# A change to a kernel

A Trainium2 kernel in raw Bass. Each change is traced through the code before it is run; then its result is given, and at the end why.

## The inputs

From the reference program:

~~~python
D_MODEL = 2048
BATCH = 1
SEQ = 256
DEPTH = 2
N_MIXERS = 2
N_POOL_LAYERS = (DEPTH + 1) // 2
N_ATTN_LAYERS = DEPTH // 2
EPS = 1e-6
POOL_WINDOWS = (2, 4, 8, 16)
N_POOL_GROUPS = 4
POOL_GROUP_DIM = D_MODEL // N_POOL_GROUPS
POOL_IN = 2 * D_MODEL
N_HEADS = 16
HEAD_DIM = D_MODEL // N_HEADS
ATTN_WIDTH = N_HEADS * HEAD_DIM
ROT_DIM = HEAD_DIM // 4
IDX_HEADS = 16
IDX_DIM = 64
IDX_ROT = IDX_DIM // 4
ROPE_THETA = 500000.0
TOP_K_MAX = 256
Q_BLOCK = 128
ATTN_SPLITS = (ATTN_WIDTH, 2 * ATTN_WIDTH, 3 * ATTN_WIDTH, 4 * ATTN_WIDTH,
               4 * ATTN_WIDTH + IDX_HEADS * IDX_DIM,
               4 * ATTN_WIDTH + IDX_HEADS * IDX_DIM + IDX_DIM)
ATTN_IN = 4 * ATTN_WIDTH + IDX_HEADS * IDX_DIM + IDX_DIM + IDX_HEADS
DEPTH_2 = 1
M_HEADS = 4
M_HEAD_DIM = 256
M_WIDTH = M_HEADS * M_HEAD_DIM
M_CHUNK = 128
CONV_WIDTH = 4
A_HEADS = 8
A_HEAD_DIM = 128
A_WIDTH = A_HEADS * A_HEAD_DIM
MOBA_BLOCK = 256
MOBA_TOPK = 3
ROPE_THETA_2 = 10000.0
D_FF = 4 * D_MODEL
def setup_inputs(seed=0):
    out = dict(first_inputs(seed))
    for name, value in second_inputs(seed + 1).items():
        if name != "x":
            out[name + "_2"] = value
    return out
def setup_inputs(seed=0):
    import zlib
    import numpy as np
    out = dict(_drawn_inputs(seed))
    spreads = {}
    factors = {'norm_g': 4.995, 'conv_b_2': 8.0, 'i_bias_2': 64.0}
    for name, (base, spread) in spreads.items():
        noise = np.random.default_rng([zlib.crc32(name.encode()), seed]).standard_normal(out[name].shape)
        drawn = base * np.exp(spread * noise) if base else spread * noise
        out[name] = __import__('jax').numpy.asarray(drawn.astype(out[name].dtype))
    for name, factor in factors.items():
        out[name] = (out[name] * factor).astype(out[name].dtype)
    return out
~~~

## The kernel

This version passes the check below. Parts that the changes do not touch are left out, as marked.

~~~python
from contextlib import ExitStack, contextmanager
import concourse.bass as bass
import numpy as np
from concourse import mybir
F32 = mybir.dt.float32
F32R = mybir.dt.float32r
I32 = mybir.dt.int32
ALU = mybir.AluOpType
ACT = mybir.ActivationFunctionType
P = 128
S = 256
NT = S // P
D = 2048
KC = D // P
NBLK = 512
KPC = 2
CPB = KC // KPC
RAW = 8
SPL = 4
AHEAD = 3
EPS = 1e-6
HD = 128
CAUS = P + S
# ... lines 24 to 34 left out
C_ID, C_TRI, C_CUM, C_ONE, C_FRQ = 0, 128, 512, 640, 768
FRQ1, FRQI, FRQ2 = 16, 8, 64
C_ALL = C_FRQ + FRQ1 + FRQI + FRQ2
PHASES = {}
def _plan():
# ... lines 40 to 45 left out
    ):
        PHASES[name] = (b, a, blocks)
# ... lines 48 to 53 stand in the diff
    for name, jobs, split in (
        ("norm0", 4, True), ("pool_v", 4, True), ("group", 4, True), ("norm1", 4, True), ("idx_q", 2, False),
# ... lines 56 to 59 left out
        JOBS[name], SPLITS[name] = n, s
# ... lines 61 to 71 left out
class Chain:
    def __init__(self, eng, sem):
        self.eng, self.sem, self.n, self.off = eng, sem, 0, 0
# ... lines 75 to 79 left out
    def loop(self, first, last, per):
        start = self.n
        with self.eng.Fori(first, last) as b:
            self.off = (b - first) * per if per else 0
            yield b
        assert self.n - start == per, f"{self.n - start} steps, not {per}"
        self.n, self.off = start + per * (last - first), 0
# ... lines 87 to 93 stand in the diff
        def sem(name):
            return ctx.enter_context(nc.semaphore(name))
# ... lines 96 to 100 left out
        XA, XB = (xa_hi, xa_lo), (xb_hi, xb_lo)
        T = sb("T", [P, 4, 2 * D])
        stage = sb("stage", [P, NT, NBLK])
        tmp = sb("tmp", [P, 4, S])
        wide = sb("wide", [P, D])
        probs_t = sb("probs_t", [P, 2, CAUS])
# ... lines 107 to 113 stand in the diff
        csil = sb("csil", [P, KC])
        scl = sb("scl", [P, 2, KC])
# ... lines 116 to 126 left out
        ps = ctx.enter_context(nc.psum_tensor("ps", [P, 8, 512], F32))
        ident, tri, cum = con[:, C_ID:C_ID + P], con[:, C_TRI:C_TRI + CAUS], con[:, C_CUM:C_CUM + P]
        ones, freqs = con[:, C_ONE:C_ONE + P], con[:, C_FRQ:C_ALL]
        def tok(i, cols=D, at=0):
            return T[:, i, at:at + NT * cols].rearrange("p (t n) -> p t n", t=NT)
        def feat(i, n=KC):
            return T[:, i, 0:n * S].rearrange("p (f t) -> p f t", t=S)
        T0, T1, T2, T3 = (tok(i) for i in range(4))
# ... lines 135 to 144 stand in the diff
        probs = tmp[:].rearrange("p f t -> p (f t)")[:, 0:2 * CAUS].rearrange("p (b n) -> p b n", b=2)
# ... lines 146 to 152 left out
        C_, G0, G1, PSC, MIXP, FFNP, CVB, MLN = (vec1[:, 16 * i:16 * i + 16] for i in range(8))
        def job_bank(n):
            return n % 2 * 2 + 4 if isinstance(n, int) else 4
        landed = [sem(f"landed{i}") for i in range(RAW)]
        hi_ready, lo_ready, w_used = sem("hi_ready"), sem("lo_ready"), sem("w_used")
        acc_free = sem("acc_free")
# ... lines 159 to 172 stand in the diff
        sc_ready, relu_ready, sc_used = sem("sc_ready"), sem("relu_ready"), sem("sc_used")
        lg_ready, masked, exp_ready = sem("lg_ready"), sem("masked"), sem("exp_ready")
        pt_ready, pt_copied, pv_ready, o_done = sem("pt_ready"), sem("pt_copied"), sem("pv_ready"), sem("o_done")
        conv_in, conv_done = sem("conv_in"), sem("conv_done")
# ... lines 177 to 192 left out
        up = plain(w_up_2[0], 0)
        SOURCES = {
            "pool_v": plain(pool_w_in[0], 0), "pool_gate": plain(pool_w_in[0], D), "group": src_group,
            "pool_out": plain(pool_w_out[0], 0), "idx_q": plain(attn_w_in[0], IDX_COL),
            "idx_kw": narrow(attn_w_in[0], IDX_COL + 1024, 80), "qk": plain(attn_w_in[0], 0),
            "v": plain(attn_w_in[0], 2 * D), "gate": plain(attn_w_in[0], 3 * D), "attn_out": plain(attn_w_out[0], 0),
            "m_qk": plain(w_in_2[0], 0), "m_v": plain(w_in_2[0], 2048), "m_o": plain(w_in_2[0], 3072),
# ... lines 200 to 203 left out
        FB, FA, _ = PHASES["ffn"]
# ... lines 205 to 223 stand in the diff
                (0, 64, 16, norm_mix_pre_2[0]), (0, 80, 16, norm_ffn_pre_2[0]), (0, 96, 16, conv_b_2[0]),
                (0, 112, 8, mlstm_norm_2[0]), (1, 0, 16, conv_w_2[0, 0]), (1, 16, 16, conv_w_2[0, 1]),
                (1, 32, 16, conv_w_2[0, 2]), (1, 48, 16, conv_w_2[0, 3]),
            ):
                sp.dma_start(stage[row:row + n, v, 0:P], src.rearrange("(r n) -> r n", n=P)).then_inc(vec_landed, 16)
            with nc.allow_non_contiguous_dma(reason="a position to a partition"):
                for i, pos in enumerate((positions, positions_2)):
# ... lines 231 to 259 stand in the diff
                load_phase(name)
# ... lines 261 to 265 left out
                load_phase(name)
# ... lines 267 to 279 stand in the diff
            with sp.Fori(0, 3) as i:
# ... lines 281 to 288 left out
            sp.wait_ge(out_stored, 16 * NT)
        @block.gpsimd
        def _(pool):
            def tokens(dram):
# ... lines 293 to 306 stand in the diff
            pool.wait_ge(combined, 8)
            widen(final_g.rearrange("(a n) -> a n", a=1))
            pool.wait_ge(res_done, 1)
            pool.dma_start(tokens(resid[1]), T0[:]).then_inc(res_stored, 16)
# ... lines 311 to 318 left out
        def _(act):
# ... lines 320 to 329 left out
            def split(n, s, X, g, src):
                act.wait_ge(tp_evac, n + 1)
                nc.scalar.copy(X[0][:, bass.ds(g * 4, 4), :], src).then_inc(xh_ready, 1)
            def blk(B, hooks=None, last=False):
                for o in range(AHEAD, CPB if last else CPB + AHEAD):
# ... lines 335 to 347 stand in the diff
            def splits(name, X):
# ... lines 349 to 360 left out
            act.wait_ge(vec_done, 1)
# ... lines 362 to 379 stand in the diff
                hi(0, o)
            def pool_v(b, B, A):
                act.wait_ge(tp_ready, b + JOBS["pool_v"])
# ... lines 383 to 388 stand in the diff
            for o in range(AHEAD, CPB + AHEAD):
# ... lines 390 to 399 left out
                def each(b, B, A):
                    act.wait_ge(tp_ready, job)
                    act.wait_ge(combined, b + COMBINED[name])
                    evac(stage[:], A, B * CPB + CPB)
# ... lines 404 to 408 left out
            def to_stage(name, norm=None, cols=NBLK):
                def each(b, B, A):
                    act.wait_ge(tp_ready, b + JOBS[name])
                    if norm:
                        act.wait_ge(x_ready, SPLITS[norm] + 4)
                    evac(stage[:, :, 0:cols], A, B * CPB + CPB, cols=cols)
                return each
# ... lines 416 to 418 left out
            for h in range(IDX_HEADS):
# ... lines 420 to 422 left out
                nc.scalar.activation(probs[:, h % 2, :], ps[:, 4 + h % 4, 0:CAUS], ACT.Relu).then_inc(relu_ready, 1)
            phase("qk", to_stage("qk"))
# ... lines 425 to 430 stand in the diff
                if i >= 2 or h >= DSA_HEADS:
                    act.wait_ge(pv_ready, h - 1)
                nc.scalar.copy(probs_t[:, i % 2, :], ps[:, 6 + i % 2, 0:CAUS]).then_inc(pt_copied, 1)
# ... lines 434 to 455 left out
            def conv_silu(b):
# ... lines 457 to 463 stand in the diff
            blk(B0)
            act.wait_ge(tp_ready, JOBS["m_qk"] + 4)
# ... lines 466 to 495 left out
            def branch(b, first=False):
                B, A = b + B0, b * 2 + A0
# ... lines 498 to 517 left out
            def up(e, half, B, A, after=None):
                for h in range(2):
                    def mid():
                        split(e * 2 + (J + h - 1), e * 2 + (X0 + h - 1), XB, (2 * half + h - 1) % 4, tmp[:])
                    blk(B + h, {6: mid} if h == 1 or after == "up" else None)
                    act.wait_ge(tp_ready, e * 2 + (J + h))
                    if after == "norm":
                        act.wait_ge(x_ready, X0)
                    elif after is None:
                        act.wait_ge(combined, e * 4 + (C0 - 4))
                    evac(stage[:], A + h, (B + h) * CPB + CPB, ACT.Relu)
# ... lines 529 to 553 left out
        def _(dve):
            step = Chain(dve, dve_step)
            tt, ts, stt = nc.vector.tensor_tensor, nc.vector.tensor_scalar, nc.vector.scalar_tensor_tensor
            def lo(B, o):
# ... lines 558 to 578 stand in the diff
            def leave(n, dst, scale=None, shift=None, bank=None):
                dve.wait_ge(tp_ready, n + 1)
                p0 = job_bank(n) if bank is None else bank
                src = ps[:, p0:p0 + 2, :].rearrange("p b (f t) -> p (b f) t", t=S)
# ... lines 583 to 595 left out
                def out(b):
                    leave(b + JOBS[name], tmp[:], None if scale is None else scale[:, bass.ds(b * 4, 4)])
# ... lines 598 to 612 left out
            def norm_jobs(name, X, scale, shift=None):
                bufs = (tmp[:], stage_f)
                for g in range(5):
                    if g < 4:
                        leave(JOBS[name] + g, bufs[g % 2], scale[:, 4 * g:4 * g + 4],
# ... lines 618 to 639 stand in the diff
            ang, turns = (tmp[:].rearrange("p f t -> p (f t)")[:, k * 512:k * 512 + NT * 88]
# ... lines 641 to 653 left out
            dve.sem_inc(sin_in, 1)
            dve.wait_ge(vec_tp, 1)
            step(nc.vector.tensor_copy(vec1[:, 0:120], ps[:, 4, 0:120]))
# ... lines 657 to 694 stand in the diff
                lo(B0, o)
# ... lines 696 to 703 left out
            for g in (2, 3):
                out(g)
                low(g)
# ... lines 707 to 733 stand in the diff
            dve.wait_ge(tp_ready, n + 1)
            nc.vector.tensor_copy(ki_t, ps[:, 4 + n % 2 * 2, 0:S]).then_inc(tp_evac, 1)
            step(nc.vector.tensor_copy(score, tri))
            for h in range(IDX_HEADS):
# ... lines 738 to 741 left out
                dve.sem_inc(sc_used, 1)
            def carry():
# ... lines 744 to 750 stand in the diff
                    carry()
                    step(nc.vector.match_replace(score[:, a:z], best[:, t, :], score[:, a:z], TAKEN))
# ... lines 753 to 759 stand in the diff
            phase("v")
            phase("gate")
            def attention(h0, e0, heads, name, g0, mask, gate):
                for i in range(heads + 4):
# ... lines 764 to 778 left out
                    if 2 <= i < heads + 2:
# ... lines 780 to 791 left out
                        dve.sem_inc(o_done, 1)
# ... lines 793 to 822 stand in the diff
            blk(B0)
            dve.wait_ge(acc_free, A0 + 1)
# ... lines 825 to 882 left out
            for n in range(2):
# ... lines 884 to 891 left out
                dve.sem_inc(staged, 1)
                leave(JOBS["mlstm"] + n, x_tmp, MLN[:, 4 * n:4 * n + 4], bank=2)
# ... lines 894 to 904 stand in the diff
            phase("g_a")
            B0, A0, n = PHASES["branch"]
            out, low = outs("branch", XB)
            def branch(b, first=False):
                B, A = b + B0, b * 2 + A0
# ... lines 910 to 925 left out
            out(3)
# ... lines 927 to 933 stand in the diff
                step(tt(T3[:, t, :], T3[:, t, :], T2[:, t, :], ALU.add))
            dve.sem_inc(res_done, 1)
# ... lines 936 to 940 left out
            def up(e, half, B, A, after=None):
                for h in range(2):
                    hooks = None
                    if h == 1 or after == "up":
                        j, g = e * 2 + (h - 1), (2 * half + h - 1) % 4
                        hooks = {5: lambda: leave(j + J, tmp[:]), 6: lambda: low_part(j + X0, XB, g, tmp[:])}
                    blk(B + h, hooks)
                    dve.wait_ge(acc_free, A + (h + 1))
                    tt(stage[:], stage[:], stage[:], ALU.mult).then_inc(staged, 1)
# ... lines 950 to 966 left out
            with step.loop(0, 3, 0) as i:
                up(i * 2 + 2, 0, i * 8 + (FB + 6), i * 12 + (FA + 8))
                dn(i * 2 + 1, 1, i * 8 + (FB + 8), i * 12 + (FA + 10))
                up(i * 2 + 3, 1, i * 8 + (FB + 10), i * 12 + (FA + 14))
# ... lines 971 to 977 stand in the diff
        @block.tensor
        def _(pe):
            mm = nc.tensor.matmul
# ... lines 981 to 992 left out
            def blk(B, A, X, free, mid=None, cols=NBLK):
                if free:
                    pe.wait_ge(acc_free, A - 1)
                for j in range(CPB):
                    chunk(B, j, X, KPC * j, A, j == 0, j == CPB - 1, cols)
                    if j == 3 and mid:
                        mid()
            def phase(name, X, job=None, cols=NBLK):
                B0, A0, n = PHASES[name]
                blk(B0, A0, X, A0 >= 2, cols=cols)
                if n > 1:
                    if A0 < 2:
                        blk(1 + B0, 1 + A0, X, False, (lambda: job(0)) if job else None)
                    with pe.Fori(2 if A0 < 2 else 1, n) as b:
                        blk(b + B0, b + A0, X, True, (lambda: job(b - 1)) if job else None)
                if job:
                    job(n - 1)
            def job(n, src, ready, value, bank=None):
                pe.wait_ge(ready, value)
                if bank is not None or not isinstance(n, int):
                    pe.wait_ge(tp_evac, n)
                elif n >= 2:
                    pe.wait_ge(tp_evac, n - 1)
                p0 = job_bank(n) if bank is None else bank
                for f in range(4):
                    for t in range(NT):
                        at = f % 2 * S + t * P
                        ins = nc.tensor.transpose(ps[:, p0 + f // 2, at:at + P], src[:, t, f * P:(f + 1) * P], ident)
                ins.then_inc(tp_ready, 1)
            def stage_job(name):
                return lambda b: job(b + JOBS[name], stage, staged, b + (STAGED[name] + 1))
            def norm_jobs(name, i, src):
                for g in range(4):
                    job(JOBS[name] + g, src[:, :, g * NBLK:(g + 1) * NBLK], xn_ready, i + 1)
            pe.wait_ge(vec_landed, 16 * 12)
            pe.wait_ge(in_landed, 16 * 5)
# ... lines 1029 to 1048 stand in the diff
                pe.wait_ge(acc_free, b + (PHASES["pool_v"][1] + 1))
                pe.wait_ge(tp_evac, n)
                p0 = job_bank(n)
                for f in range(4):
                    for u in range(NT):
                        ins = mm(ps[:, p0 + f // 2, f % 2 * S:f % 2 * S + S],
                                 stage[:, u, f * P:(f + 1) * P], amat[:, bass.ds(b, 1), u, :].rearrange("p a t -> p (a t)"),
# ... lines 1056 to 1065 stand in the diff
            for j in range(CPB):
                if j % 2 == 0:
                    pe.wait_ge(acc_free, A0 + j // 2 - 1)
                chunk(B0, j, XB, KPC * j, A0 + j // 2, j % 2 == 0, j % 2 == 1)
                if j in (5, 7):
                    group_job((j - 5) // 2)
            group_job(2)
# ... lines 1073 to 1078 stand in the diff
            phase("idx_kw", XB, cols=80)
            n = JOBS["idx_kw"]
# ... lines 1081 to 1086 left out
            for h in range(IDX_HEADS):
                if h >= 4:
                    pe.wait_ge(relu_ready, h - 3)
                rows = slice(h % 2 * 64, h % 2 * 64 + 64)
                for t, (a, z) in enumerate(((0, P), (P, CAUS))):
                    ins = mm(ps[:, 4 + h % 4, a:z], qi_t[rows, h // 2, t * P:(t + 1) * P], ki_t[rows, 0:z - a],
                             start=True, stop=True)
                ins.then_inc(sc_ready, 1)
# ... lines 1095 to 1100 stand in the diff
                    if i < heads:
                        h = h0 + i
# ... lines 1103 to 1177 left out
            def branch(b, first=False):
                for half in range(2):
                    A = b * 2 + (A0 + half)
# ... lines 1181 to 1195 left out
            def up(e, B, A, after=None):
                for h in range(2):
                    blk(B + h, A + h, XA, True, (lambda: ffn_job(e * 2 + (h - 1))) if h == 1 or after == "up" else None)
# ... lines 1199 to 1231 left out
    col = C_FRQ
    for theta, width, half in ((500000.0, 32, FRQ1), (500000.0, 16, FRQI), (10000.0, 128, FRQ2)):
# ... lines 1234 to 1243 left out
def kernel(**inputs):
# ... lines 1245 to 1247 left out
    arrays, args = {}, {}
    for name in _INS:
        a = np.ascontiguousarray(inputs[name])
        arrays[f"in_{name}"] = a
        args[name] = nc.dram_tensor(f"in_{name}", a.shape, mybir.dt.from_np(a.dtype), kind="ExternalInput").ap()
# ... lines 1253 to 1259 stand in the diff
    r = run_bass_kernel_spmd(nc, [arrays], core_ids=[0])
    return r.results[0]["out"]
~~~

## The check

Each version is built for the chip and then run in the instruction-level simulator with its race detector on. The run must end, and the outputs must be finite and agree with the reference within bounds. A version can fail by a data race, a semaphore race, a deadlock, NaN or inf, wrong values, a read of memory that it has not written, or a refusal by the build. The simulator fills memory that was never written with NaN and refuses most reads of bytes that still belong to an earlier tile.

## Change 1, to the kernel above

~~~diff
--- before.py
+++ after.py
@@ -48,6 +48,8 @@
         b, a = b + blocks, a + accs
     return b
 N_BLOCKS = _plan()
+RIDERS = {"pool_v": 2, "pool_gate": 3, "pool_out": 4, "v": 5}
+RIDE = {u: 2 * KC + 2 * KC * (u - 2) for u in RIDERS.values()}
 JOBS, SPLITS = {}, {}
 def _jobs():
     n = s = 0
@@ -87,7 +89,7 @@
 def build(nc, x, c, positions, norm_g, mod_w, mod_b, pool_w_in, pool_w_grp, pool_scale, pool_w_out, attn_w_in,
           attn_w_out, final_g, positions_2, norm_mix_pre_2, w_in_2, conv_w_2, conv_b_2, i_bias_2, f_bias_2,
           mlstm_norm_2, w_branch_m_2, w_branch_a_2, w_out_2, norm_mix_post_2, norm_ffn_pre_2, w_up_2, w_down_2,
-          norm_ffn_post_2, consts, windows, mod_rows, resid, out):
+          norm_ffn_post_2, consts, windows, gate_row, resid, out):
     with ExitStack() as ctx:
         def sb(name, shape, dt=F32):
             return ctx.enter_context(nc.sbuf_tensor(name, shape, dt))
@@ -107,7 +109,7 @@
         con = sb("con", [P, C_ALL])
         pick = sb("pick", [P, CAUS])
         vec1, vec2 = sb("vec1", [P, P]), sb("vec2", [P, P])
-        vec3 = sb("vec3", [P, 64])
+        vec3 = sb("vec3", [P, 2 * KC])
         rot = sb("rot", [P, 2, NT, FRQ1 + FRQI + FRQ2])
         posi = sb("posi", [P, 2, NT], I32)
         posf = sb("posf", [P, 2, NT])
@@ -135,10 +137,12 @@
         qk_t = T[:, 0:2, :].rearrange("p a (f t) -> p (a f) t", t=S)
         amat = T[:, 2, 0:4 * NT * S].rearrange("p (g u t) -> p g u t", g=4, u=NT)
         mod_raw = T[:, 1:3, :].rearrange("p a (s n) -> p (a s) n", n=D)
-        mod_acc = T[:, 3, :].rearrange("p (a n) -> p a n", a=2)
+        sum_first = T[:, 3, :].rearrange("p (a n) -> p a n", a=2)
+        mod_acc = [sum_first[:, 0], sum_first[:, 1], T[:, 0, 0:D], T[:, 0, D:2 * D], T[:, 0, 0:D], wide[:]]
+        ride_raw = T[:, 3, :].rearrange("p (s n) -> p s n", s=4)
         qi_t = feat(3, 8)
         ki_t = T[:, 3, 2048:2048 + S]
-        score = T[:, 3, 2560:2560 + CAUS]
+        score = probs_t[:, 0, :]
         m_v, m_o = T1[:, :, 0:1024], T1[:, :, 1024:2048]
         m_num = T[:, 2, 0:2048].rearrange("p (h t n) -> p h t n", h=M_HEADS, t=NT)
         a_v = tok(3, 1024)
@@ -159,14 +163,15 @@
         staged, combined = sem("staged"), sem("combined")
         tp_ready, tp_evac, xh_ready, x_ready = sem("tp_ready"), sem("tp_evac"), sem("xh_ready"), sem("x_ready")
         dve_step, act_step = sem("dve_step"), sem("act_step")
-        in_landed, vec_landed, amat_landed = sem("in_landed"), sem("vec_landed"), sem("amat_landed")
+        in_landed, x_landed, vec_landed, amat_landed = sem("in_landed"), sem("x_landed"), sem("vec_landed"), sem("amat_landed")
         vec_tp, vec_done = sem("vec_tp"), sem("vec_done")
         csil_ready, sin_in, rot_ready = sem("csil_ready"), sem("sin_in"), sem("rot_ready")
         mod_landed = [sem(f"mod_landed{i}") for i in range(4)]
+        ride_landed = [sem(f"ride_landed{i}") for i in range(4)]
         mod_used, acc_zero, bias_landed = sem("mod_used"), sem("acc_zero"), sem("bias_landed")
-        mod_sum, row_ready, row_stored = sem("mod_sum"), sem("row_ready"), sem("row_stored")
-        rows_back, sq_done, ms_ready, root_ready, xn_ready = (
-            sem("rows_back"), sem("sq_done"), sem("ms_ready"), sem("root_ready"), sem("xn_ready"))
+        mod_sum, sum_taken, row_ready, row_stored = sem("mod_sum"), sem("sum_taken"), sem("row_ready"), sem("row_stored")
+        sq_done, ms_ready, root_ready, xn_ready = (
+            sem("sq_done"), sem("ms_ready"), sem("root_ready"), sem("xn_ready"))
         wide_landed, wide_used = sem("wide_landed"), sem("wide_used")
         res_landed, res_stored, res_done = sem("res_landed"), sem("res_stored"), sem("res_done")
         scl_ready, picked = sem("scl_ready"), sem("picked")
@@ -205,19 +210,23 @@
         block = ctx.enter_context(nc.Block())
         @block.sync
         def _(sp):
-            def load(src, name_b, b, j, B, first=False, cols=NBLK):
+            def load(src, b, j, B, first=False, cols=NBLK):
                 if not first:
                     sp.wait_ge(lo_ready, B * CPB + (j + 1 - RAW))
                 sp.dma_start(raw[:, j, :, 0:cols], src(b, j)).then_inc(landed[j], 16)
             def load_phase(name, cols=NBLK):
                 B0, _, n = PHASES[name]
-                src = SOURCES[name]
+                src, u = SOURCES[name], RIDERS.get(name)
                 for j in range(CPB):
-                    load(src, name, 0, j, B0, first=B0 == 0, cols=cols)
+                    load(src, 0, j, B0, first=B0 == 0, cols=cols)
+                    if u:
+                        ride(u, 0, j, first=u == 2 and j < 4)
                 if n > 1:
                     with sp.Fori(1, n) as b:
                         for j in range(CPB):
-                            load(src, name, b, j, b + B0, cols=cols)
+                            load(src, b, j, b + B0, cols=cols)
+                            if u:
+                                ride(u, b, j)
             sp.dma_start(con[:], consts).then_inc(in_landed, 16)
             for v, row, n, src in (
                 (0, 0, 16, c[0]), (0, 16, 16, norm_g[0]), (0, 32, 16, norm_g[1]), (0, 48, 16, pool_scale[0]),
@@ -231,29 +240,21 @@
                     sp.dma_start(posi[:, i, :], pos[0].rearrange("(t p) -> p t", p=P)).then_inc(in_landed, 16)
             for i, bias in enumerate((i_bias_2, f_bias_2)):
                 sp.dma_start(ifb[:, 4 * i:4 * i + 4], bias[0:1, :].to_broadcast([P, 4])).then_inc(in_landed, 16)
-            mw = mod_w.rearrange("i (k p) (u n) -> p i u k n", p=P, n=D)
-            mb = mod_b.rearrange("i (u n) -> (i u) n", n=D)
-            def third(u, first=False):
-                sp.wait_ge(acc_zero, u + 1)
-                sp.dma_start(mod_acc[0:1, bass.ds(u % 2, 1), :], mb[bass.ds(u, 1), :].unsqueeze(1)
-                             ).then_inc(bias_landed, 16)
+            sp.dma_start(T0[:], x[0].rearrange("(t p) n -> p t n", p=P)).then_inc(x_landed, 16)
+            mws = [mod_w[i].rearrange("(k p) (u n) -> p u k n", p=P, n=D) for i in range(2)]
+            for u in range(2):
                 for k in range(KC):
-                    if not (first and k < 4):
-                        sp.wait_ge(mod_used, u * KC + (k - 3))
-                    sp.dma_start(mod_raw[:, k % 4:k % 4 + 1, :], mw[:, bass.ds(u // 3, 1), bass.ds(u % 3, 1), k, :]
-                                 .rearrange("p a b n -> p (a b) n")).then_inc(mod_landed[k % 4], 16)
-            third(0, first=True)
-            with sp.Fori(1, 6) as u:
-                third(u)
-            sp.dma_start(T0[:], x[0].rearrange("(t p) n -> p t n", p=P)).then_inc(in_landed, 16)
-            for i in range(2):
-                for u in range(2):
-                    sp.wait_ge(row_stored, 16 * 6)
-                    row = 32 * i + 16 * u
-                    sp.dma_start(stage[row:row + 16, 0, 128:256], mod_rows[3 * i + u].rearrange("(r n) -> r n", n=P)
-                                 ).then_inc(rows_back, 16)
-            sp.wait_ge(mod_used, 6 * KC)
-            sp.dma_start(amat[:], windows).then_inc(amat_landed, 16)
+                    if u or k >= 4:
+                        sp.wait_ge(mod_used, u * KC + k - 3)
+                    sp.dma_start(mod_raw[:, k % 4, :], mws[0][:, u, k, :]).then_inc(mod_landed[k % 4], 16)
+            def ride(u, b, j, first=False):
+                if not first:
+                    sp.wait_ge(mod_used, b * CPB + (RIDE[u] + j - 3))
+                sp.dma_start(ride_raw[:, j % 4:j % 4 + 1, :],
+                             mws[u // 3][:, u % 3, bass.ds(b * 4 + j // 2, 1), j % 2 * 1024:j % 2 * 1024 + 1024]
+                             ).then_inc(ride_landed[j % 4], 16)
+            sp.wait_ge(xn_ready, 1)
+            sp.wait_ge(scl_ready, 1)
             load_phase("pool_v")
             load_phase("pool_gate")
             for name in ("group", "pool_out", "idx_q"):
@@ -267,13 +268,13 @@
             def ffn_up(e, B, first=False):
                 for h in range(2):
                     for j in range(CPB):
-                        load(lambda b, j: up(e * 2 + h, j), "", 0, j, B + h)
+                        load(lambda b, j: up(e * 2 + h, j), 0, j, B + h)
             def ffn_down(e, B):
                 for h in range(2):
                     for j in range(CPB):
                         load(lambda b, j: down[:, bass.ds(e, 1), KPC * (j % 4):KPC * (j % 4) + KPC,
                                                NBLK * (2 * h + j // 4):NBLK * (2 * h + j // 4) + NBLK]
-                             .rearrange("p e k n -> p (e k) n"), "", 0, j, B + h)
+                             .rearrange("p e k n -> p (e k) n"), 0, j, B + h)
             ffn_up(0, FB)
             ffn_up(1, FB + 2)
             ffn_down(0, FB + 4)
@@ -293,14 +294,26 @@
                 return dram.rearrange("(t p) n -> p t n", p=P)
             def widen(row):
                 pool.dma_start(wide[:], row.to_broadcast([P, D])).then_inc(wide_landed, 16)
+            def bias(u):
+                pool.wait_ge(acc_zero, u + 1)
+                if u:
+                    pool.wait_ge(bias_landed, 16 * u)
+                pool.dma_start(mod_acc[u][0:1, :], mod_b[u // 3:u // 3 + 1, u % 3 * D:u % 3 * D + D]
+                               ).then_inc(bias_landed, 16)
+            for u in range(2):
+                bias(u)
+            pool.wait_ge(mod_used, 2 * KC)
+            pool.dma_start(amat[:], windows).then_inc(amat_landed, 16)
+            for u in (2, 3, 4):
+                bias(u)
             pool.wait_ge(tp_ready, JOBS["pool_v"] + 4)
             pool.dma_start(T2[:], tokens(x[0])).then_inc(res_landed, 16)
-            pool.wait_ge(row_stored, 16 * 6)
-            widen(mod_rows[2:3, :])
+            bias(5)
             pool.wait_ge(combined, 4)
             pool.dma_start(tokens(resid[0]), T2[:]).then_inc(res_stored, 16)
             pool.wait_ge(x_ready, SPLITS["attn"] + 4)
-            widen(mod_rows[5:6, :])
+            pool.wait_ge(row_stored, 16)
+            widen(gate_row)
             pool.wait_ge(pv_ready, DSA_HEADS)
             pool.wait_ge(res_stored, 16)
             pool.dma_start(T0[:], tokens(resid[0])).then_inc(res_landed, 16)
@@ -335,13 +348,13 @@
                     hi(B, o)
                     if hooks and o in hooks:
                         hooks[o]()
-            def phase(name, each, job=None):
+            def phase(name, each, job=None, at=6):
                 B0, A0, n = PHASES[name]
                 blk(B0)
                 each(0, B0, A0)
                 if n > 1:
                     with act.Fori(1, n) as b:
-                        blk(b + B0, {6: lambda: job(b - 1)} if job else None)
+                        blk(b + B0, {at: lambda: job(b - 1)} if job else None)
                         each(b, b + B0, b + A0)
                 if job:
                     job(n - 1)
@@ -362,18 +375,8 @@
             nc.scalar.activation(csil[:], C_, ACT.Silu).then_inc(csil_ready, 1)
             act.wait_ge(sin_in, 1)
             nc.scalar.activation(rot[:], rot[:], ACT.Sin).then_inc(rot_ready, 1)
-            def row(u):
-                act.wait_ge(mod_sum, u + 1)
-                if not isinstance(u, int):
-                    act.wait_ge(row_stored, u * 16)
-                nc.scalar.copy(wide[0:1, :].rearrange("p (b n) -> p b n", b=4), ps[0:1, 0:4, :]).then_inc(row_ready, 1)
-                act.wait_ge(row_ready, u + 1)
-                act.dma_start(mod_rows[bass.ds(u, 1), :], wide[0:1, :]).then_inc(row_stored, 16)
-            row(0)
-            with act.Fori(1, 6) as u:
-                row(u)
-            act.wait_ge(in_landed, 16 * 6)
-            act.wait_ge(mod_used, 6 * KC)
+            act.wait_ge(x_landed, 16)
+            act.wait_ge(mod_used, 2 * KC)
             squares(0, T0, T1)
             norm_splits("norm0", XA)
             for o in range(AHEAD):
@@ -383,6 +386,8 @@
                 act.wait_ge(x_ready, SPLITS["norm0"] + 4)
                 evac(stage[:], A, B * CPB + CPB)
             phase("pool_v", pool_v, splits("pool_v", XB))
+            act.wait_ge(mod_sum, 3)
+            nc.scalar.copy(wide[:].rearrange("p (b n) -> p b n", b=4), ps[:, 4:8, :]).then_inc(sum_taken, 1)
             phase("pool_gate", lambda b, B, A: evac(T1[:, :, bass.ds(b * NBLK, NBLK)], A, B * CPB + CPB, ACT.Silu))
             B0, A0, _ = PHASES["group"]
             jg, sg = JOBS["group"], SPLITS["group"]
@@ -425,6 +430,10 @@
             act.wait_ge(res_stored, 16)
             phase("v", lambda b, B, A: evac(T2[:, :, bass.ds(b * NBLK, NBLK)], A, B * CPB + CPB))
             act.wait_ge(picked, 1)
+            act.wait_ge(mod_sum, 6)
+            nc.scalar.copy(wide[0:1, :].rearrange("p (b n) -> p b n", b=4), ps[0:1, 4:8, :]).then_inc(row_ready, 1)
+            act.wait_ge(row_ready, 1)
+            act.dma_start(gate_row, wide[0:1, :]).then_inc(row_stored, 16)
             phase("gate", lambda b, B, A: evac(T3[:, :, bass.ds(b * NBLK, NBLK)], A, B * CPB + CPB, ACT.Silu))
             def copy_probs(h, i):
                 act.wait_ge(pt_ready, h + 1)
@@ -457,7 +466,7 @@
                 act.wait_ge(conv_in, b + 1)
                 nc.scalar.activation(feat(0)[:, bass.ds(b * 4, 4), :], tmp[:], ACT.Silu).then_inc(conv_done, 1)
             act.wait_ge(res_stored, 32)
-            phase("m_qk", to_stage("m_qk", "norm2"), conv_silu)
+            phase("m_qk", to_stage("m_qk", "norm2"), conv_silu, at=9)
             phase("m_v", lambda b, B, A: evac(m_v[:, :, bass.ds(b * NBLK, NBLK)], A, B * CPB + CPB))
             phase("m_o", lambda b, B, A: evac(m_o[:, :, bass.ds(b * NBLK, NBLK)], A, B * CPB + CPB, ACT.Sigmoid))
             B0, A0, _ = PHASES["m_if"]
@@ -558,21 +567,32 @@
                 dve.wait_ge(hi_ready, (B + o // CPB) * CPB + (o % CPB + 1))
                 tt(w_lo[:, o % SPL], raw[:, o % RAW], w_hi[:, o % SPL].bitcast(F32), ALU.subtract
                    ).then_inc(lo_ready, 1)
-            def blk(B, hooks=None, last=False):
+            def blk(B, hooks=None, last=False, ride=None, b=None, ride_to=CPB + AHEAD):
                 for o in range(AHEAD, CPB if last else CPB + AHEAD):
                     lo(B, o)
+                    if ride and o < ride_to:
+                        rider(ride, b, o)
                     if hooks and o in hooks:
                         hooks[o]()
             def phase(name, each=None, out=None, low=None, per=0):
                 B0, A0, n = PHASES[name]
-                blk(B0)
+                u = RIDERS.get(name)
+                if u:
+                    for o in range(AHEAD):
+                        rider(u, 0, o)
+                blk(B0, ride=u, b=0)
                 if each:
                     each(0, A0)
                 if n > 1:
-                    with step.loop(1, n, per) as b:
-                        blk(b + B0, {5: lambda: out(b - 1), 6: lambda: low(b - 1)} if out else None)
+                    hooks = lambda b: {5: lambda: out(b - 1), 6: lambda: low(b - 1)} if out else None
+                    with step.loop(1, n - 1 if u else n, per) as b:
+                        blk(b + B0, hooks(b), ride=u, b=b)
                         if each:
                             each(b, b + A0)
+                    if u:
+                        blk(n - 1 + B0, hooks(n - 1), ride=u, b=n - 1, ride_to=CPB)
+                        if each:
+                            each(n - 1, n - 1 + A0)
                 if out:
                     out(n - 1)
                     low(n - 1)
@@ -618,22 +638,21 @@
                               None if shift is None else shift[:, 4 * g:4 * g + 4])
                     if g:
                         low_part(SPLITS[name] + g - 1, X, g - 1, bufs[(g - 1) % 2])
-            def rotate(src, heads, width, half, i, at):
+            def rotate(src, heads, half, at):
                 v = src.rearrange("p t (h d) -> p t h d", h=heads)
                 n = NT * heads * half
                 ta, tb = (tmp[:].rearrange("p f t -> p (f t)")[:, k * 512:k * 512 + n]
                           .rearrange("p (t h d) -> p t h d", t=NT, h=heads) for k in range(2))
-                for t in range(NT):
-                    x1, x2 = v[:, t, :, 0:half], v[:, t, :, half:2 * half]
-                    cosb, sinb = (rot[:, k, t:t + 1, at:at + half].to_broadcast([P, heads, half]) for k in range(2))
-                    a, b = ta[:, t], tb[:, t]
-                    step(tt(a, x1, cosb, ALU.mult))
-                    step(tt(b, x2, sinb, ALU.mult))
-                    step(tt(a, a, b, ALU.subtract))
-                    step(tt(b, x1, sinb, ALU.mult))
-                    step(tt(x2, x2, cosb, ALU.mult))
-                    step(tt(x2, x2, b, ALU.add))
-                    step(nc.vector.tensor_copy(x1, a))
+                x1, x2 = v[:, :, :, 0:half], v[:, :, :, half:2 * half]
+                cosb, sinb = (rot[:, k, :, at:at + half].unsqueeze(2).to_broadcast([P, NT, heads, half])
+                              for k in range(2))
+                step(tt(ta, x1, cosb, ALU.mult))
+                step(tt(tb, x2, sinb, ALU.mult))
+                step(tt(ta, ta, tb, ALU.subtract))
+                step(tt(tb, x1, sinb, ALU.mult))
+                step(tt(x2, x2, cosb, ALU.mult))
+                step(tt(x2, x2, tb, ALU.add))
+                step(nc.vector.tensor_copy(x1, ta))
             dve.wait_ge(in_landed, 16 * 5)
             step(nc.vector.tensor_copy(posf[:], posi[:]))
             cos, sin = rot[:, 0], rot[:, 1]
@@ -657,38 +676,52 @@
             step(nc.vector.tensor_copy(vec2[:, 0:64], ps[:, 5, 0:64]))
             dve.sem_inc(vec_done, 1)
             def clear(u):
-                if not isinstance(u, int) or u >= 2:
-                    dve.wait_ge(mod_sum, u - 1)
-                zero = tri[:, P:P + 1].unsqueeze(1).to_broadcast([P, 1, D])
-                nc.vector.tensor_copy(mod_acc[:, bass.ds(u % 2, 1), :], zero).then_inc(acc_zero, 1)
-            def third(u):
-                dve.wait_ge(bias_landed, u * 16 + 16)
-                acc = mod_acc[:, bass.ds(u % 2, 1), :]
+                zero = tri[:, P:P + 1].to_broadcast([P, D])
+                nc.vector.tensor_copy(mod_acc[u], zero).then_inc(acc_zero, 1)
+            clear(0)
+            clear(1)
+            dve.wait_ge(csil_ready, 1)
+            for u in range(2):
+                dve.wait_ge(bias_landed, 16 * u + 16)
                 for k in range(KC):
-                    dve.wait_ge(mod_landed[k % 4], u * 64 + (k // 4 + 1) * 16)
-                    stt(acc, mod_raw[:, k % 4:k % 4 + 1, :], csil[:, k:k + 1], acc, ALU.mult, ALU.add
+                    dve.wait_ge(mod_landed[k % 4], 16 * (4 * u + k // 4 + 1))
+                    stt(mod_acc[u], mod_raw[:, k % 4, :], csil[:, k:k + 1], mod_acc[u], ALU.mult, ALU.add
                         ).then_inc(mod_used, 1)
-                    dve.wait_ge(mod_used, u * KC + (k + 1))
-                    if k == 8:
-                        clear(u + 1)
-            clear(0)
-            dve.wait_ge(csil_ready, 1)
-            third(0)
-            with step.loop(1, 6, 0) as u:
-                third(u)
-            dve.wait_ge(vec_tp, 2)
-            step(nc.vector.tensor_copy(vec3[:], ps[:, 4, 0:64]))
-            for i, g in enumerate((G0, G1)):
-                step(ts(scl[:, i, :], vec3[:, 32 * i + 16:32 * i + 32], 1.0, None, ALU.add))
-                step(tt(scl[:, i, :], scl[:, i, :], g, ALU.mult))
+                    dve.wait_ge(mod_used, u * KC + k + 1)
+            def rider(u, b, o):
+                if o == 0 and isinstance(b, int):
+                    dve.wait_ge(bias_landed, 16 * u + 16)
+                c0 = b * CPB + (o % CPB + o // CPB * CPB)
+                at = o % 2 * 1024
+                lap = b * 2 + (2 * KC // 16 * 4 * (u - 2) + o // 4 + 1)
+                dve.wait_ge(ride_landed[o % 4], lap * 16)
+                acc = mod_acc[u][:, at:at + 1024]
+                stt(acc, ride_raw[:, o % 4, :], csil[:, bass.ds(b * 4 + o // 2, 1)], acc, ALU.mult, ALU.add
+                    ).then_inc(mod_used, 1)
+                dve.wait_ge(mod_used, c0 + (RIDE[u] + 1))
+            def shift_scale(i, what, u):
+                dve.wait_ge(mod_sum, u + 1)
+                dst = vec3[:, 16 * i:16 * i + 16] if what == "shift" else scl[:, i, :]
+                step(nc.vector.tensor_copy(dst, ps[:, 6, 0:KC]))
+                if what == "scale":
+                    step(ts(dst, dst, 1.0, None, ALU.add))
+                    step(tt(dst, dst, (G0, G1)[i], ALU.mult))
+                dve.sem_inc(sum_taken, 1)
+            shift_scale(0, "shift", 0)
+            shift_scale(0, "scale", 1)
             dve.sem_inc(scl_ready, 1)
             rstd(0, NT, D)
             normed(T0, T0)
             norm_jobs("norm0", XA, scl[:, 0, :], vec3[:, 0:16])
+            clear(2)
+            clear(3)
             for o in range(AHEAD):
                 lo(0, o)
             phase("pool_v", None, *outs("pool_v", XB))
+            dve.wait_ge(mod_sum, 3)
+            clear(4)
             phase("pool_gate")
+            shift_scale(1, "shift", 3)
             B0, A0, _ = PHASES["group"]
             out, low = outs("group", XA, PSC)
             for o in range(AHEAD, CPB + AHEAD):
@@ -707,27 +740,32 @@
             def add_residual(name, k, dst):
                 def each(b, A):
                     dve.wait_ge(acc_free, A + 1)
-                    dve.wait_ge(wide_landed, 16 * k)
+                    if k == 1:
+                        dve.wait_ge(sum_taken, 3)
+                    else:
+                        dve.wait_ge(wide_landed, 16)
                     dve.wait_ge(res_landed, 16 * k)
                     cols = bass.ds(b * NBLK, NBLK)
                     step(tt(stage[:], stage[:], wide[:, cols].unsqueeze(1).to_broadcast([P, NT, NBLK]), ALU.mult))
                     tt(dst[:, :, cols], dst[:, :, cols], stage[:], ALU.add).then_inc(combined, 1)
                 return each
             phase("pool_out", add_residual("pool_out", 1, T2), per=1)
+            shift_scale(1, "scale", 4)
+            clear(5)
             rstd(1, NT, D)
             normed(T0, T2)
-            norm_jobs("norm1", XB, scl[:, 1, :], vec3[:, 32:48])
+            norm_jobs("norm1", XB, scl[:, 1, :], vec3[:, 16:32])
             def index_q(b, A):
                 dve.wait_ge(acc_free, A + 1)
-                rotate(stage[:], 8, 64, FRQI, 0, FRQ1)
+                rotate(stage[:], 8, FRQI, FRQ1)
                 dve.sem_inc(staged, 1)
             n0 = JOBS["idx_q"]
             phase("idx_q", index_q, lambda b: leave(b + n0, qi_t[:, bass.ds(b * 4, 4), :]), lambda b: None,
-                  per=14)
+                  per=7)
             B0, A0, _ = PHASES["idx_kw"]
             blk(B0)
             dve.wait_ge(acc_free, A0 + 1)
-            rotate(stage[:, :, 0:64], 1, 64, FRQI, 0, FRQ1)
+            rotate(stage[:, :, 0:64], 1, FRQI, FRQ1)
             step(ts(idx_w[:], stage[:, :, 64:80], IDX_HEADS ** -0.5 * 64 ** -0.5, None, ALU.mult))
             nc.vector.tensor_copy(stage[:, :, 64:128], stage[:, :, 0:64]).then_inc(staged, 1)
             n = JOBS["idx_kw"]
@@ -744,7 +782,7 @@
                 nc.vector.tensor_copy(small[:, 10, 0:1], posf[:, 0, 0:1])
             def query_key(b, A):
                 dve.wait_ge(acc_free, A + 1)
-                rotate(stage[:], 4, HD, FRQ1, 0, 0)
+                rotate(stage[:], 4, FRQ1, 0)
                 for t, (a, z) in enumerate(((0, P), (P, CAUS))):
                     carry()
                     step(nc.vector.max(best[:, t, :], score[:, a:z]))
@@ -753,7 +791,7 @@
                 dve.sem_inc(staged, 1)
             n1 = JOBS["qk"]
             phase("qk", query_key, lambda b: leave(b + n1, qk_t[:, bass.ds(b * 4, 4), :]), lambda b: None,
-                  per=18)
+                  per=11)
             step(ts(score, score, 0.5 * (TAKEN + FAR), UNPICKED, ALU.is_gt, ALU.mult))
             step(tt(pick[:], score, tri, ALU.add))
             dve.sem_inc(picked, 1)
@@ -793,30 +831,39 @@
                         if j % 4 == 3:
                             dve.sem_inc(staged, 1)
             dve.wait_ge(acc_free, PHASES["gate"][1] + 4)
+            dve.wait_ge(row_stored, 16)
             attention(0, 0, DSA_HEADS, "attn", 0, pick[:], T3)
             phase("attn_out", add_residual("attn_out", 2, T0), per=1)
             rstd(2, NT, D)
-            dve.wait_ge(wide_landed, 48)
+            dve.wait_ge(wide_landed, 32)
             for t in range(NT):
                 step(stt(T0[:, t, :], T0[:, t, :], rs[:, t:t + 1], wide[:], ALU.mult, ALU.mult))
             dve.sem_inc(res_done, 1)
             rstd(3, NT, D)
             normed(T1, T0)
             norm_jobs("norm2", XB, MIXP)
-            def conv(b):
-                dve.wait_ge(tp_ready, b + (JOBS["m_qk"] + 1))
+            def conv(b, f):
+                if f == 0:
+                    dve.wait_ge(tp_ready, b + (JOBS["m_qk"] + 1))
                 p0 = job_bank(b + JOBS["m_qk"])
-                u = ps[:, p0:p0 + 2, :].rearrange("p b (f t) -> p (b f) t", t=S)
-                for f in range(4):
-                    col = b * 4 + f
-                    w = [vec2[:, bass.ds(col + 16 * k, 1)] for k in range(4)]
-                    step(ts(tmp[:, f, :], u[:, f, :], w[3], CVB[:, bass.ds(col, 1)], ALU.mult, ALU.add))
-                    for k in range(3):
-                        lag = 3 - k
-                        step(stt(tmp[:, f, lag:S], u[:, f, 0:S - lag], w[k], tmp[:, f, lag:S], ALU.mult, ALU.add))
-                dve.sem_inc(tp_evac, 1)
-                dve.sem_inc(conv_in, 1)
-            phase("m_qk", None, conv, lambda b: dve.wait_ge(conv_done, b + 1), per=16)
+                u = ps[:, p0 + f // 2, f % 2 * S:f % 2 * S + S]
+                col = b * 4 + f
+                w = [vec2[:, bass.ds(col + 16 * k, 1)] for k in range(4)]
+                step(ts(tmp[:, f, :], u, w[3], CVB[:, bass.ds(col, 1)], ALU.mult, ALU.add))
+                for k in range(3):
+                    lag = 3 - k
+                    step(stt(tmp[:, f, lag:S], u[:, 0:S - lag], w[k], tmp[:, f, lag:S], ALU.mult, ALU.add))
+                if f == 3:
+                    dve.sem_inc(tp_evac, 1)
+                    dve.sem_inc(conv_in, 1)
+            B0, A0, n = PHASES["m_qk"]
+            blk(B0)
+            with step.loop(1, n, 16) as b:
+                dve.wait_ge(conv_done, b - 1)
+                blk(b + B0, {5 + f: (lambda f=f: conv(b - 1, f)) for f in range(4)})
+            dve.wait_ge(conv_done, 3)
+            for f in range(4):
+                conv(3, f)
             phase("m_v")
             phase("m_o")
             B0, A0, _ = PHASES["m_if"]
@@ -894,11 +941,11 @@
                 low_part(SPLITS["mlstm"] + n, XA, n, x_tmp)
             def rotary_full(b, A):
                 dve.wait_ge(acc_free, A + 1)
-                rotate(stage[:], 4, HD, FRQ2, 1, FRQ1 + FRQI)
+                rotate(stage[:], 4, FRQ2, FRQ1 + FRQI)
                 dve.sem_inc(staged, 1)
             n2 = JOBS["a_qk"]
             phase("a_qk", rotary_full, lambda b: leave(b + n2, feat(2)[:, bass.ds(b * 4, 4), :]), lambda b: None,
-                  per=14)
+                  per=7)
             phase("a_v")
             attention(DSA_HEADS + M_HEADS, DSA_HEADS, MOBA_HEADS, "moba", 2, tri, None)
             phase("g_m")
@@ -927,7 +974,7 @@
             low(3)
             phase("mix_out")
             rstd(5, NT, D)
-            dve.wait_ge(wide_landed, 64)
+            dve.wait_ge(wide_landed, 48)
             dve.wait_ge(res_landed, 48)
             for t in range(NT):
                 step(stt(T2[:, t, :], T2[:, t, :], rs[:, t:t + 1], wide[:], ALU.mult, ALU.mult))
@@ -971,7 +1018,7 @@
                 dn(i * 2 + 2, 0, i * 8 + (FB + 12), i * 12 + (FA + 16))
             dn(7, 1, FB + 30, FA + 44, last=True)
             rstd(7, NT, D)
-            dve.wait_ge(wide_landed, 80)
+            dve.wait_ge(wide_landed, 64)
             for t in range(NT):
                 step(stt(T1[:, t, :], T1[:, t, :], rs[:, t:t + 1], wide[:], ALU.mult, ALU.mult))
                 tt(T1[:, t, :], T1[:, t, :], T3[:, t, :], ALU.add).then_inc(out_done, 1)
@@ -1029,20 +1076,21 @@
             nc.tensor.transpose(ps[:, 4, 0:120], stage[0:120, 0, 0:P], ident[0:120, 0:120])
             nc.tensor.transpose(ps[:, 5, 0:64], stage[0:64, 1, 0:P], ident[0:64, 0:64]).then_inc(vec_tp, 1)
             def total(u):
-                pe.wait_ge(mod_used, u * KC + KC)
-                if not isinstance(u, int):
-                    pe.wait_ge(row_ready, u)
+                pe.wait_ge(mod_used, RIDE[u] + 2 * KC if u >= 2 else KC * (u + 1))
+                if u:
+                    pe.wait_ge(sum_taken, u)
+                for f in range(KC):
+                    ins = mm(ps[:, 6, f:f + 1], mod_acc[u][:, f * P:(f + 1) * P], ones[:, 0:1], start=True, stop=True)
+                ins.then_inc(mod_sum, 1)
+            def total_gate(u, rows):
+                pe.wait_ge(mod_used, RIDE[u] + 2 * KC)
                 for q in range(4):
-                    ins = mm(ps[0:1, q:q + 1, :], ones[:, 0:1],
-                             mod_acc[:, bass.ds(u % 2, 1), q * NBLK:(q + 1) * NBLK], start=True, stop=True)
+                    ins = mm(ps[0:rows, 4 + q, :], ones[:, 0:rows], mod_acc[u][:, q * NBLK:(q + 1) * NBLK],
+                             start=True, stop=True)
                 ins.then_inc(mod_sum, 1)
             total(0)
-            with pe.Fori(1, 6) as u:
-                total(u)
-            pe.wait_ge(rows_back, 64)
-            pe.wait_ge(vec_done, 1)
-            nc.tensor.transpose(ps[:, 4, 0:64], stage[0:64, 0, P:2 * P], ident[0:64, 0:64]).then_inc(vec_tp, 1)
-            pe.wait_ge(scl_ready, 1)
+            total(1)
+            pe.wait_ge(sum_taken, 2)
             norm_jobs("norm0", 0, T0)
             def pool(b):
                 n = b + JOBS["pool_v"]
@@ -1056,10 +1104,13 @@
                                  start=u == 0, stop=u == NT - 1)
                 ins.then_inc(tp_ready, 1)
             pe.wait_ge(x_ready, SPLITS["norm0"] + 4)
-            pe.wait_ge(row_ready, 6)
             pe.wait_ge(amat_landed, 16)
             phase("pool_v", XA, pool)
+            pe.wait_ge(tp_evac, JOBS["pool_v"] + 4)
+            total_gate(2, P)
             phase("pool_gate", XA)
+            total(3)
+            pe.wait_ge(sum_taken, 4)
             B0, A0, _ = PHASES["group"]
             pe.wait_ge(x_ready, SPLITS["pool_v"] + 4)
             group_job = stage_job("group")
@@ -1073,6 +1124,9 @@
             group_job(3)
             pe.wait_ge(x_ready, SPLITS["group"] + 4)
             phase("pool_out", XA)
+            pe.wait_ge(tp_evac, JOBS["group"] + 4)
+            total(4)
+            pe.wait_ge(sum_taken, 5)
             norm_jobs("norm1", 1, T0)
             pe.wait_ge(x_ready, SPLITS["norm1"] + 4)
             phase("idx_q", XB, stage_job("idx_q"))
@@ -1095,6 +1149,8 @@
             pe.wait_ge(relu_ready, IDX_HEADS)
             phase("qk", XB, stage_job("qk"))
             phase("v", XB)
+            pe.wait_ge(tp_evac, JOBS["qk"] + 8)
+            total_gate(5, 1)
             phase("gate", XB)
             def attention(h0, e0, heads, name, q, k, v, ready, value, rows_of=1, width=HD):
                 for i in range(heads + 3):
@@ -1253,7 +1309,7 @@
     for name, a in zip(("consts", "windows"), shape_constants()):
         arrays[f"in_{name}"] = a
         args[name] = nc.dram_tensor(f"in_{name}", a.shape, F32, kind="ExternalInput").ap()
-    args["mod_rows"] = nc.dram_tensor("mod_rows", (6, D), F32).ap()
+    args["gate_row"] = nc.dram_tensor("gate_row", (1, D), F32).ap()
     args["resid"] = nc.dram_tensor("resid", (2, S, D), F32).ap()
     args["out"] = nc.dram_tensor("out", (1, S, D), F32, kind="ExternalOutput").ap()
     build(nc, **args)
~~~

### Trace

1. Hunks in order.
- `RIDERS`/`RIDE`: u 2 to 5 ride on pool_v, pool_gate, pool_out and v, at counts 32, 64, 96, 128.
- `gate_row` replaces `mod_rows`; `vec3` shrinks to 32 columns.
- `mod_acc` becomes two halves of T3, then T0 low, T0 high, T0 low, `wide`; `ride_raw` is four 1024-column slots of T3; `score` moves to `probs_t[:, 0]`.
- Semaphores: `x_landed`, `ride_landed`, `sum_taken` added; `rows_back` removed.
- SP: x loads early, u 0 and 1 load up front, `ride` interleaves with weight loads.
- Pool queue: biases, `amat`, `widen(gate_row)`.
- ACT: gate copies from banks 4 to 7; conv hook at 9.
- DVE: riders, merged `rotate`, `shift_scale`, conv split over hooks, `wide_landed` values lowered by 16.
- PE: `total` into bank 6, `total_gate` into banks 4 to 7.

2. Opening sums. SP for u=0 waits only from k=4, value 1; for u=1, k=0 it waits 13, which is slot 0's last use (k=12). DVE waits `16 * (4 * u + k // 4 + 1)`: u=1, k=15 gives 128, the eighth landing in slot 3. Each bias DMA waits `acc_zero`, and the first `stt` waits `bias_landed`, so zero, bias and accumulation are ordered. `pool.wait_ge(bias_landed, 16 * u)` keeps bias increments one at a time. The Trainium skill's DMA page warns against two in-flight DMAs sharing a semaphore; here none overlap on `bias_landed`, and raw slots have one semaphore each.

3. Is bank 6 safe, and the dropped `vec_done` wait on PE? `total(0)` writes bank 6, while the vector transposes occupy 4 and 5. `norm_jobs` rewrites bank 4 only after `pe.wait_ge(sum_taken, 2)`, which DVE raises after its stepped copies out of 4 and 5. `total(1)` waits `sum_taken` 1. Each column of bank 6 is one start-and-stop matmul, so clearing the bank's written bits costs no accumulation. Output `[128, 1]` puts feature f*128+m at partition m, column f, the layout the old transposed rows had.

4. Does the first ride overwrite live T3? Rides j=0 to 3 of u=2 have no `mod_used` wait, but SP has `sp.wait_ge(scl_ready, 1)`. DVE raises that after `mod_sum` 2, so PE has read both sums. `amat` covers `mod_raw` slot 2; it waits `mod_used` 32, the end of all `mod_raw` reads. Closed.

5. Rider arithmetic. For u=2, b=0: o=0 waits slot 0 at 16, column 0, and count 33. o=3 waits slot 3 at 16. o=8 uses `o // 4` = 2, lap 3, csil column 4, count 41. At b=2, o=10: lap 4+2+1=7, csil column 13, count 32+16+10+1=59. In the last block (b=3) o runs 3 to 7 only; o=7 gives lap 8, csil 15, count 64. So 3+8+8+8+5=32 riders. For u=5 the first lap is 25, after 24 laps for u 2 to 4. The load side waits `b*8 + RIDE + j - 3`: u=3, j=0 waits 61, slot 0's last use. At the phase change, pool_gate's loads 0 to 2 are held until counts 61 to 63; DVE reaches 64 before its `lo` at o=8. No cycle.

6. Unrolling the last DVE block makes its job number an int. Could `job_bank` now disagree with PE? norm0 takes four jobs, so pool_v starts at 4. PE runs job 2 of pool_v inside its Fori, hence bank 4. DVE's `out(2)` is `leave(6)`, and 6 % 2 = 0, also bank 4. Job 3 is int 7 on both sides, bank 6. The earlier ones are PE int 4 (bank 4) and Fori (bank 4), with DVE in bank 4. The other riding phases printed have no jobs. Closed by parity.

7. T0 as accumulator. `clear(2)` and `clear(3)` follow `norm_jobs`, whose last `leave` waits the fourth transpose, so PE has finished with T0. `clear(4)` rewrites T0 low after `mod_sum` 3, when `total_gate(2, P)` has read it. `normed(T0, T2)` comes after `mod_sum` 5. Is T0 the scratch of ACT's squares for norm1? That call is among left-out lines; with T0 it would race `total(4)`. Nothing printed shows it, so this remains a risk only.

8. The gate of u=2. PE waits `tp_evac` of all pool_v jobs, then fills banks 4 to 7 with 128 equal rows. ACT waits `mod_sum` 3 and copies them to `wide`, raising `sum_taken` to 3. `total(3)` waits 3, so increment 4 cannot pass for it. `add_residual` with k=1 waits 3. Group jobs wait 4 and norm1 jobs wait 5. The PE, ACT and DVE order at this boundary: DVE finishes its riders and `out(3)`, PE sums, ACT copies; none waits on a later item. The Pool queue reaches `bias(4)` once DVE clears, then loads the residual before `bias(5)`, so pool_out is not blocked by `acc_zero` 6.

9. u=5. `clear(5)` writes `wide` after the stepped residual products. The first ride of v waits 125 and, before it, the load waits `lo_ready` from inside qk; DVE by then has passed the head loop over relu results, so the qi_t and ki_t reads are done. `score` no longer lies there. Its new home is rewritten by `copy_probs` only after ACT's `picked` wait. `total_gate(5, 1)` waits eight qk evacuations and count 160. ACT copies row 0, waits `row_ready` itself, then issues the DMA. Only after that does gate evacuation fill T3. PE's last gate block needs `acc_free` covering gate blocks, so attention cannot reach banks 4 to 7 before ACT's read. `widen(gate_row)` waits `row_stored` 16. The printed `wide_landed` waits are 16, 32, 48, 64, matching one fewer widen.

10. `rotate`. Operands are [P, 2, heads, half]: three free dimensions. The Trainium skill's DVE scalar-operand page names the tensor_tensor layout as three 3-D patterns, and its SBUF page keeps partitions as a separate channel count, so three fit. The largest temporary is 2*4*64 = 512, exactly one half of `tmp`. Seven steps match `per=7`, and 7+4 matches 11. Each in-place value is read before it is replaced, with a step between.

11. Conv. Four hooks of four steps give 16. At b=1 DVE waits `conv_done` 0; at b=3 it waits 2, so block 1's `tmp` is consumed before conv(2) overwrites it; then 3 before conv(3). DVE's f=0 at o=5 needs PE's job after chunk 3, whose `lo` is done. f=3 comes at o=8, and ACT waits `conv_in` at hook 9 having issued `hi` 8. Setting ACT's hook at 6 would have starved `lo` 7; 9 avoids it. DVE no longer waits `conv_done` 4. The next printed DVE wait, `acc_free` at m_if, follows ACT's last Silu in a strict-FIFO queue with m_v and m_o evacuations between. The readers of T0's features are left out, so that part rests on this order.

12. Weighing. Counts, laps, banks and boundary waits all close. The riskiest new access is u=4's accumulator in T0 low, closed against DVE by `dve.wait_ge(mod_sum, u + 1)` before `normed`; the unseen squares scratch and the dropped final `conv_done` wait remain. No certain fault stands, so the forecast is a pass, with a data race the main alternative.

Verdict before the run: it passes the check (chance of passing: 77 in 100).

### Result

The version passed the check.

## Why change 1 passed

A near version failed with a data race:

~~~text
RaceCondition: Single-core race (core 0)
READ(T) without proper synchronization with prior op WRITE(T) that updates ride_landed2 to 400, but this READ only waited on ride_landed2 >= 384. The prior op is SDMA packets on HWDGE queue of SP (qSPDynamicHW) engines 0,1,2,3,4,5,6,7,8,9,10,11,12,13,14,15 (#343 on engine 0).
Prior Instruction I-850 :  SP DMACopy wait:S[mod_used]>=127 out=[dt.float32@T_set+14336:[[16384, 128], [1, 1024]]] in=[dt.float32@in_mod_w_set+13373440:[[6144, 128], [1, 1024]]] queue=qSPDynamicHW mode=Copy oob_is_err=True cce_op=AluOpType.bypass single_packet=False ant_dge_precooked=True  update:S[ride_landed2]+=16
[cut]
~~~

From that version to this one:

~~~diff
--- before.py
+++ after.py
@@ -143,5 +143,5 @@
         qi_t = feat(3, 8)
         ki_t = T[:, 3, 2048:2048 + S]
-        score = T[:, 3, 2560:2560 + CAUS]
+        score = probs_t[:, 0, :]
         m_v, m_o = T1[:, :, 0:1024], T1[:, :, 1024:2048]
         m_num = T[:, 2, 0:2048].rearrange("p (h t n) -> p h t n", h=M_HEADS, t=NT)
@@ -349,5 +349,5 @@
                     if hooks and o in hooks:
                         hooks[o]()
-            def phase(name, each, job=None):
+            def phase(name, each, job=None, at=6):
                 B0, A0, n = PHASES[name]
                 blk(B0)
@@ -355,5 +355,5 @@
                 if n > 1:
                     with act.Fori(1, n) as b:
-                        blk(b + B0, {6: lambda: job(b - 1)} if job else None)
+                        blk(b + B0, {at: lambda: job(b - 1)} if job else None)
                         each(b, b + B0, b + A0)
                 if job:
@@ -467,5 +467,5 @@
                 nc.scalar.activation(feat(0)[:, bass.ds(b * 4, 4), :], tmp[:], ACT.Silu).then_inc(conv_done, 1)
             act.wait_ge(res_stored, 32)
-            phase("m_qk", to_stage("m_qk", "norm2"), conv_silu)
+            phase("m_qk", to_stage("m_qk", "norm2"), conv_silu, at=9)
             phase("m_v", lambda b, B, A: evac(m_v[:, :, bass.ds(b * NBLK, NBLK)], A, B * CPB + CPB))
             phase("m_o", lambda b, B, A: evac(m_o[:, :, bass.ds(b * NBLK, NBLK)], A, B * CPB + CPB, ACT.Sigmoid))
@@ -832,4 +832,5 @@
                             dve.sem_inc(staged, 1)
             dve.wait_ge(acc_free, PHASES["gate"][1] + 4)
+            dve.wait_ge(row_stored, 16)
             attention(0, 0, DSA_HEADS, "attn", 0, pick[:], T3)
             phase("attn_out", add_residual("attn_out", 2, T0), per=1)
~~~

The easiest place to break is the storage of `score`, which stays live until the threshold and `pick` steps just after qk. The first u=5 ride loads, issued with v's weights, can start earlier. In the near version `score` was `T[:, 3, 2560:2560 + CAUS]`, elements 14848 to 15231 of a partition's row in `T`. Ride slot 2 is `T[:, 3, 2048:3072]`, 14336 to 15359, so it covers `score`.

The message names that slot: I-850 writes `T_set+14336` with 1024 columns, after `S[mod_used]>=127`. That is `RIDE[5] + 2 - 3`, the first slot-2 load of v; its increment takes `ride_landed2` to 400, lap 25. The reader had waited only for 384, lap 24. SP's weight load before it asks only for `lo_ready` of an early chunk of the last qk block, so nothing orders this write after DVE's last reads of `score`, in the later qk blocks and just after qk. The message does not print the reading instruction; likely it is a `score` read in `query_key` or the threshold step after it.

The line that prevents this is `score = probs_t[:, 0, :]`, with no bytes in `T`. Its next printed writer, `copy_probs`, comes after ACT's `act.wait_ge(picked, 1)`, which DVE signals after the last printed read of `score`. `ki_t` also lies in slot 2, but the head loop that uses it ends before DVE enters qk. The rule comes from the message: a read must be ordered after the DMA's write, for instance by a wait for the DMA's own increment, or be ordered before the write.

The trace in hindsight. The forecast was right. Step 9 decided it: it noted that `score` "no longer lies there" and closed the new home by `picked`, but never computed the overlap with slot 2, and step 12 called u=4's accumulator the riskiest access instead. Step 11 is false in "The next printed DVE wait, acc_free at m_if": `phase("m_v")` comes first, and its `lo` waits on `hi_ready`. The ride counts 41, 59, 64, 32 riders and laps 3, 7, 8 and 25 recount correctly. The pass settles for the checker the two doubts resting on left-out lines: norm1's squares scratch in step 7 and the readers of T0's features in step 11. It settles nothing about the chip.

To carry over. When a change streams prefetched data through a region that also holds another buffer, compute both element ranges and check that the first prefetch waits for that buffer's last read, because its slot-reuse wait may count only its own consumers.
